# A change to a kernel

A Trainium2 kernel in raw Bass. Each change is traced through the code before it is run; then its result is given, and at the end why.

## The inputs

From the reference program:

~~~python
D_MODEL = 1024
BATCH = 1
SEQ = 256
DEPTH = 1
NORM_EPS = 1e-6
N_MOD = 6
MLA_HEADS = 8
MLA_Q_LORA = 768
MLA_KV_LORA = 256
MLA_NOPE = 64
MLA_ROPE = 32
MLA_QK = MLA_NOPE + MLA_ROPE
MLA_VDIM = 64
MLA_WIDTH = MLA_HEADS * MLA_VDIM
ROPE_THETA = 10000.0
ATTN_QBLOCK = 128
MOBA_HEADS = 8
MOBA_HDIM = 64
MOBA_WIDTH = MOBA_HEADS * MOBA_HDIM
MOBA_BLOCK = 256
MOBA_TOPK = 3
MOBA_QBLOCK = 32
D_MIX = MLA_WIDTH + MOBA_WIDTH
IN_WIDTHS = (MLA_Q_LORA, MLA_KV_LORA, MLA_ROPE, MOBA_WIDTH, MOBA_WIDTH, MOBA_WIDTH)
D_IN = sum(IN_WIDTHS)
REL_BUCKETS = 32
REL_MAX_DIST = 1024
PEER_NKEYS = 128
PEER_EXPERTS = PEER_NKEYS * PEER_NKEYS
PEER_HEADS = 8
PEER_TOPK = 16
PEER_DKEY = 128
PEER_HALF = PEER_DKEY // 2
PEER_TBLOCK = 128
kernel_name = "hymba_mla_moba_peer_adaln_layer"
_drawn_inputs = setup_inputs
def setup_inputs(seed: int = 0) -> dict:
    key = jax.random.key(seed)
    ks = jax.random.split(key, 20)
    f32 = jnp.float32
    def nrm(k, shape, scale):
        return jax.random.normal(k, shape, f32) * scale
    def gain(k, shape):
        return 1.0 + 0.02 * jax.random.normal(k, shape, f32)
    L, D = DEPTH, D_MODEL
    offset = jax.random.randint(ks[2], (BATCH, 1), 0, 1024, dtype=jnp.int32)
    return {
        "x": nrm(ks[0], (BATCH, SEQ, D), 1.0),
        "c": nrm(ks[1], (BATCH, D), 1.0),
        "positions": (jnp.arange(SEQ, dtype=jnp.int32)[None, :] + offset).astype(jnp.int32),
        "w_ada": nrm(ks[3], (L, D, N_MOD * D), 0.5 * D ** -0.5),
        "b_ada": nrm(ks[4], (L, N_MOD * D), 0.02),
        "g_mix": gain(ks[5], (L, D)),
        "w_in": nrm(ks[6], (L, D, D_IN), D ** -0.5),
        "g_qa": gain(ks[7], (L, MLA_Q_LORA)),
        "w_uq": nrm(ks[8], (L, MLA_Q_LORA, MLA_HEADS * MLA_QK), MLA_Q_LORA ** -0.5),
        "g_kva": gain(ks[9], (L, MLA_KV_LORA)),
        "w_ukv": nrm(ks[10], (L, MLA_KV_LORA, MLA_HEADS * (MLA_NOPE + MLA_VDIM)), MLA_KV_LORA ** -0.5),
        "rel_bias": nrm(ks[11], (REL_BUCKETS, MOBA_HEADS), 0.5),
        "w_out": nrm(ks[12], (L, D_MIX, D), D_MIX ** -0.5),
        "g_ffn": gain(ks[13], (L, D)),
        "w_pq": nrm(ks[14], (L, D, PEER_HEADS * PEER_DKEY), D ** -0.5),
        "peer_keys": nrm(ks[15], (L, PEER_HEADS, 2, PEER_NKEYS, PEER_HALF), PEER_HALF ** -0.5),
        "peer_u": nrm(ks[16], (L, PEER_EXPERTS, D), D ** -0.5),
        "peer_v": nrm(ks[17], (L, PEER_EXPERTS, D), PEER_HEADS ** -0.5),
        "g_final": gain(ks[18], (D,)),
    }
def setup_inputs(seed=0):
    import zlib
    import numpy as np
    out = dict(_drawn_inputs(seed))
    spreads = {}
    factors = {'b_ada': 3.813, 'g_mix': 8.0, 'g_qa': 8.0, 'g_kva': 8.0, 'g_ffn': 6.344, 'g_final': 2.914}
    for name, (base, spread) in spreads.items():
        noise = np.random.default_rng([zlib.crc32(name.encode()), seed]).standard_normal(out[name].shape)
        drawn = base * np.exp(spread * noise) if base else spread * noise
        out[name] = __import__('jax').numpy.asarray(drawn.astype(out[name].dtype))
    for name, factor in factors.items():
        out[name] = (out[name] * factor).astype(out[name].dtype)
    return out
~~~

## The kernel

This version passes the check below. Parts that the changes do not touch are left out, as marked.

~~~python
from contextlib import ExitStack
import numpy as np
import concourse.bass as bass
from concourse import mybir
F32 = mybir.dt.float32
F32R = mybir.dt.float32r
BF16 = mybir.dt.bfloat16
I32 = mybir.dt.int32
U32 = mybir.dt.uint32
ALU = mybir.AluOpType
ACT = mybir.ActivationFunctionType
AX = mybir.AxisListType
P = 128
T = 256
TT = T // P
D = 1024
KD = D // P
EPS = 1e-6
Q_LORA, KV_LORA = 768, 256
CQ, CKV = Q_LORA // P, KV_LORA // P
HEADS = 8
NOPE, ROPE, HDIM = 64, 32, 64
MLA_SCALE = float((NOPE + ROPE) ** -0.5)
MOBA_SCALE = float(HDIM ** -0.5)
PAIRS = HEADS // 2
NKEYS = 128
PH = 8
TOPK = 16
GT = 8
GROUPS = T // GT
ACT_ROWS = 6
LAST_U = 28
BLOCKS = NKEYS
LOWEST = -3.0e38
MASKED = -1.0e30
THETA = 10000.0
SH_A, SC_A, GT_A, SH_F, SC_F, GT_F = (KD * i for i in range(6))
ADA = 6 * KD
ADA_FIRST = 2 * KD
ADA_BESIDE = 2 * KD
ADA_RING = ADA - ADA_BESIDE
V_B, V_GMIX, V_GQA, V_GKVA, V_GFFN = 0, 48, 56, 62, 64
V_INV, V_SGN, V_EPS = 72, 73, 74
NVEC = 76
TWO_PI = 2.0 * np.pi
# ... lines 46 to 49 left out
ROUND = 12582912.0
PI_IN = 3.1415925
HALF_PI = float(np.float32(np.pi / 2))
TILES = ([("cq", i) for i in range(CQ)] + [("ckv", i) for i in range(CKV)] + [("kr", 0), ("kr", 1)]
         + [("mq", i) for i in range(PAIRS)] + [("mk", i) for i in range(PAIRS)]
         + [("mv", i) for i in range(TT)]
         + [("qn", i) for i in range(PAIRS)] + [("qr", i) for i in range(4)]
         + [("kn", i) for i in range(PAIRS)] + [("v", i) for i in range(TT)])
Z_TILES = TILES.index(("qn", 0))
Z_CHUNKS, UQ_CHUNKS = 22, 8
CHUNKS = Z_CHUNKS + UQ_CHUNKS + 2
POOL_LOWS = [c for c in range(CHUNKS) if c % 3 == 2]
def last_chunk(n):
    kind, i = TILES[n]
    if kind == "mv":
        return Z_CHUNKS - 1
    if kind in ("qn", "qr"):
        return Z_CHUNKS + i + (PAIRS if kind == "qr" else 0)
    if kind in ("kn", "v"):
        return CHUNKS - 2 + (kind == "v")
    return n
DVE_READS = ("cq", "ckv", "kr", "qr")
ACT_READS = ("mq", "mk", "mv", "qn", "kn", "v")
def tile_no(kind, i=0):
    return TILES.index((kind, i))
def dve_reads(n):
    return sum(kind in DVE_READS for kind, _ in TILES[:n + 1])
def act_reads(n):
    return sum(kind in ACT_READS for kind, _ in TILES[:n + 1])
def build(nc, consts, vecs, c_row, positions, xT, w_ada, w_in, w_uq, w_ukv, rel, w_out, w_pq, keys, u_tab, v_tab,
          g_final, out):
    base = (nc.sbuf_base + 63) // 64 * 64
    def place(name, at, shape, dt=F32):
        return nc.alloc_sbuf_tensor_at(name, shape, dt, offset=base + 4 * at)
    AG = place("AG", 0, [P, BLOCKS, T])
    W_IN = place("W_IN", 0, [P, 22, KD, P])
    W_UQ = place("W_UQ", 22528, [P, 8, CQ, P])
    W_UKV = place("W_UKV", 28672, [P, 2, D])
    W_INL = place("W_INL", 0, [P, Z_CHUNKS, D], F32R)
    W_UQL = place("W_UQL", 22528, [P, UQ_CHUNKS, CQ * P], F32R)
    W_UKVL = place("W_UKVL", 28672, [P, 2, D], F32R)
    WUH = place("WUH", 4608, [P, 2, CQ * P], F32R)
    SILU = place("SILU", 30720, [P, D])
    BT = place("BT", 22528, [P, HEADS, T])
    QN = place("QN", 0, [P, HEADS, T])
    QR = place("QR", 2048, [P, HEADS, T])
    OT = place("OT", 4096, [P, KD, T])
    OTL = place("OTL", 4096, [P, KD, T], F32R)
    RT = place("RT", 4096, [P, 2, T])
    W_OP = place("W_OP", 6144, [P, KD + PH, D])
    W_OPL = place("W_OPL", 6144, [P, KD + PH, D], F32R)
    W_OPH = place("W_OPH", 28672, [P, 2, D], F32R)
    KEYS = place("KEYS", 24576, [P, PH, 2 * NKEYS])
    SC = place("SC", 28672, [P, TT * PH, 2, NKEYS])
    TI = place("TI", 24576, [P, TT * PH, 2, TOPK])
    BEST = place("BEST", 25088, [P, TT * PH, TOPK])
    POS = place("POS", 25344, [P, TT * PH, TOPK], U32)
    WK = place("WK", 25600, [P, 2, 2, NKEYS])
    CAND = place("CAND", 26112, [P, 2, TOPK, TOPK])
    TV = place("TV", 26624, [P, 2, 2, TOPK])
    TIU = place("TIU", 26688, [P, 2, 2, TOPK], U32)
    BV = place("BV", 26752, [P, 2, TOPK])
    PU = place("PU", 26784, [P, 2, TOPK], U32)
    AIU = place("AIU", 25600, [P, 2, TT * PH, TOPK], U32)
    AIF = place("AIF", 26112, [P, 2, TT * PH, TOPK])
    EQ = place("EQ", 26880, [P, 4, TOPK, TOPK])
    GSUM = place("GSUM", 27904, [P, TT * PH])
    GREC = place("GREC", 27920, [P, TT * PH])
    XT = place("XT", 32768, [P, KD, T])
    HT = place("HT", 34816, [P, KD, T])
    HTL = place("HTL", 34816, [P, KD, T], F32R)
    OTH = place("OTH", 34816, [P, KD, T], F32R)
    OHI = place("OHI", 34816, [P, 2, GT, P])
    DIAG = place("DIAG", 34816, [P, KD, P])
    WH = place("WH", 34816, [P, 2, T], F32R)
    WL = place("WL", 35328, [P, 2, T], F32R)
    QM = place("QM", 36864, [P, HEADS, T])
    H2H = place("H2H", 36864, [P, KD, T], F32R)
    X1 = place("X1", 36864, [P, TT, D])
    ANG = place("ANG", 38912, [P, 3, T])
    KM = place("KM", 38912, [P, PAIRS, T])
    KN = place("KN", 39936, [P, PAIRS, T])
    H2L = place("H2L", 38912, [P, KD, T], F32R)
    GTB = place("GTB", 38912, [P, D])
    GFB = place("GFB", 39936, [P, D])
    VM = place("VM", 40960, [P, TT, 512])
    VN = place("VN", 41984, [P, TT, 512])
    QP = place("QP", 40960, [P, PH, T])
    GTOK = place("GTOK", 40960, [P, TT * PH, TOPK])
    ITOK = place("ITOK", 41216, [P, 2, TT * PH, TOPK])
    RANKED = place("RANKED", 41728, [P, 3, T])
# ... lines 141 to 144 left out
    BESIDE = (place("BESIDE0", 39936, [P, D]), place("BESIDE1", 41984, [P, D]), place("BESIDE2", 31744, [P, D]))
    RING = place("RING", 43008, [P, 4, D])
    HTH = place("HTH", 43008, [P, KD, T], F32R)
    WZH = place("WZH", 45056, [P, 2, D], F32R)
    WVH = place("WVH", 34816, [P, 2, D], F32R)
    CQH = place("CQH", 49152, [P, CQ + CKV, T], F32R)
    CQL = place("CQL", 47104, [P, CQ + CKV, T], F32R)
    CQT = place("CQT", 47104, [P, CQ + CKV, T])
    S = place("S", 47104, [P, 2, 2, T])
    PR = place("PR", 48128, [P, 2, 2, T])
    HI = place("HI", 47104, [P, 2, D], F32R)
    OHJ = place("OHJ", 47104, [P, 2, GT, P])
    AWAY = place("AWAY", 49152, [P, 2, GT, P])
    SQ = place("SQ", 49152, [P, KD, T])
    PT = place("PT", 49152, [P, 2, 2, 2, P])
    LO = place("LO", 49152, [P, 2, D], F32R)
    EPI = place("EPI", 47104, [P, TT, 2, D])
    KR = place("KR", 51200, [P, T])
    COS = place("COS", 51456, [P, T])
    SIN = place("SIN", 51712, [P, T])
    RSTD = place("RSTD", 51968, [P, T])
    CONST = place("CONST", 52224, [P, 512])
    IDENT, IOTA, MASK = CONST[:, 0:128], CONST[:, 128:256], CONST[:, 256:512]
    ONES = place("ONES", 52736, [P, P])
    VEC = place("VEC", 52864, [P, NVEC])
    MOD = place("MOD", 52952, [P, ADA])
    GAIN1 = place("GAIN1", 53000, [P, KD])
    GAIN2 = place("GAIN2", 53008, [P, KD])
    NMAX = place("NMAX", 53040, [P, 2, 2])
    SUM = place("SUM", 53048, [P, 2, 2])
    REC = place("REC", 53056, [P, 2, 2])
    SSQ = place("SSQ", 53064, [P, 3, TT])
    with ExitStack() as ctx:
        PS = ctx.enter_context(nc.psum_tensor("PS", [P, 8, 512], F32))
        def sem(name):
            return ctx.enter_context(nc.semaphore(name))
# ... lines 181 to 211 left out
        S_BANK = (4, 5, 2, 3)
        UNITS = [(g, qt) for g in range(2 * PAIRS) for qt in range(TT)]
        WIN_SPLIT = [0, 1, 2, 4, 6, 8, 10, 12, 14, 16, 18, 20, 22]
        def win_part(c):
            return [c < b for b in WIN_SPLIT[1:]].index(True)
        @block.sync
        def _(sp):
            sp.dma_start(SILU[:], c_row.partition_broadcast(P)).then_inc(s_c, 16)
            def load_ada(c):
                if c >= 4 and c != ADA_FIRST + ADA_BESIDE + c % 4:
                    sp.wait_ge(s_ada, c - 3)
                sp.dma_start(RING[:, c % 4, :], w_ada[c]).then_inc(s_ring[c % 4], 16)
            def load_in(c):
                sp.dma_start(W_IN[:, c].rearrange("p k n -> p (k n)"), w_in[:, c * D:(c + 1) * D])\
                  .then_inc(s_win[win_part(c)], 16)
# ... lines 227 to 234 left out
            def load_beside(c):
                if c >= ADA_FIRST + 3:
                    sp.wait_ge(s_ada, c - 2)
                sp.dma_start(BESIDE[c % 3][:], w_ada[c]).then_inc(s_beside[c % 3], 16)
# ... lines 239 to 252 left out
            for a in range(3):
                load_beside(ADA_FIRST + Z_CHUNKS - 9 + a)
            sp.wait_ge(s_tile, Z_TILES)
            for c in range(ADA_FIRST + ADA_BESIDE, ADA):
                load_ada(c)
            for j in range(4):
                sp.wait_ge(s_ada, ADA - 3 + j)
                sp.dma_start(RING[:, j, :], u_tab[j]).then_inc(s_ring[j], 16)
            with sp.Fori(1, BLOCKS // 4) as i:
# ... lines 262 to 279 left out
        def z_parts(c):
            if c < Z_CHUNKS:
                return W_IN[:, c].rearrange("p k n -> p (k n)"), WZH[:, c % 2, :], W_INL[:, c, :]
            c -= Z_CHUNKS
            if c < UQ_CHUNKS:
                return W_UQ[:, c].rearrange("p k n -> p (k n)"), WUH[:, c % 2, :], W_UQL[:, c, :]
            return W_UKV[:, c - UQ_CHUNKS, :], WVH[:, c % 2, :], W_UKVL[:, c - UQ_CHUNKS, :]
        @block.gpsimd
        def _(pool):
            nc.gpsimd.memset(ONES[:], 1.0).then_inc(s_ones, 1)
            nc.gpsimd.memset(QM[:], 0.0).then_inc(s_zero, 1)
            for c in POOL_LOWS:
                pool.wait_ge(s_zh, c + 1)
                a, h, to = z_parts(c)
                nc.gpsimd.tensor_tensor(to, a, h.bitcast(F32), ALU.subtract).then_inc(s_zlp, 1)
                if c == 17:
                    for k in range(CQ + CKV):
                        pool.wait_ge(s_lath, k + 1)
                        nc.gpsimd.tensor_tensor(CQL[:, k, :], CQT[:, k, :], CQH[:, k, :].bitcast(F32), ALU.subtract)\
                          .then_inc(s_latl, 1)
                if c == POOL_LOWS[1]:
                    pool.wait_ge(s_tile, 4)
                    nc.gpsimd.memset(QN[:], 0.0).then_inc(s_zeroq, 1)
                    nc.gpsimd.memset(QR[:], 0.0).then_inc(s_zeroq, 1)
            for g in range(2 * PAIRS):
                pool.wait_ge(s_oth, g + 1)
                nc.gpsimd.tensor_tensor(OTL[:, g, :], OT[:, g, :], OTH[:, g, :].bitcast(F32), ALU.subtract)\
                  .then_inc(s_otl, 1)
                if g == 2 * PAIRS - 2:
                    pool.wait_ge(s_wh, 1)
                    nc.gpsimd.tensor_tensor(W_OPL[:, 0, :], W_OP[:, 0, :], W_OPH[:, 0, :].bitcast(F32), ALU.subtract)\
                      .then_inc(s_wlp, 1)
        @block.scalar
        def _(act):
            act.wait_ge(s_c, 16)
            nc.scalar.activation(SILU[:], SILU[:], ACT.Silu).then_inc(s_silu, 1)
            act.wait_ge(s_x, 16)
            for k in range(KD):
                nc.scalar.activation(SQ[:, k, :], XT[:, k, :], ACT.Square).then_inc(s_sq, 1)
            def root(n, width, bank, to):
                act.wait_ge(s_ssq, n + 1)
                nc.scalar.activation(to[:], PS[:, bank, 0:T], ACT.Sqrt, bias=VEC[:, V_EPS:V_EPS + 1],
                                     scale=1.0 / width).then_inc(s_root, 1)
            act.wait_ge(s_vec, 16)
            root(0, D, 5, RSTD)
            def z_high(c):
                if c < 2:
                    act.wait_ge(s_ada, ADA_FIRST)
                if c < Z_CHUNKS:
                    part = win_part(c)
                    act.wait_ge(s_win[part], 16 * (WIN_SPLIT[part + 1] - WIN_SPLIT[part]))
                elif c < CHUNKS - 2:
                    act.wait_ge(s_wuq[(c - Z_CHUNKS) // 4], 16)
                else:
                    act.wait_ge(s_wukv, 16)
                src, to, _ = z_parts(c)
                if Z_CHUNKS - 4 <= c - 2 < Z_CHUNKS - 1:
                    act.wait_ge(s_mv, c - 2 - (Z_CHUNKS - 4) + 1)
                elif c >= 2:
                    act.wait_ge(s_tile, [last_chunk(n) for n in range(len(TILES))].index(c - 2) + 1
                                if c - 2 != Z_CHUNKS - 1 else Z_TILES)
                nc.scalar.copy(to, src).then_inc(s_zh, 1)
            def latent_high(k):
                act.wait_ge(s_lat, k + 1)
                nc.scalar.copy(CQH[:, k, :], CQT[:, k, :]).then_inc(s_lath, 1)
            def load_out(c):
                src, ready = (w_out, s_wout) if c < KD else (w_pq, s_wpq)
                act.dma_start(W_OP[:, c, :], src[:, c % KD].rearrange("p k n -> p (k n)")).then_inc(ready[c % KD // 4], 16)
            z_high(0)
            act.wait_ge(s_gain, 1)
            act.wait_ge(s_xn, KD)
            for k in range(KD):
                nc.scalar.activation(HTH[:, k, :], HT[:, k, :], ACT.Identity, scale=GAIN1[:, k:k + 1],
                                     bias=MOD[:, SH_A + k:SH_A + k + 1]).then_inc(s_hh, 1)
            z_high(1)
            for n, (kind, i) in enumerate(TILES):
                bank = n % 4
                for c in range(last_chunk(n - 1) + 3 if n else 2, min(last_chunk(n) + 3, CHUNKS)):
                    z_high(c)
                if kind in ACT_READS:
                    act.wait_ge(s_tile, n + 1)
                if kind in ("cq", "ckv"):
                    act.wait_ge(s_dread, n + 1)
                    nc.scalar.activation(SQ[:, n, :], CQT[:, n, :], ACT.Square).then_inc(s_sq, 1)
                elif kind in ("mq", "qn"):
                    to = QM if kind == "mq" else QN
                    act.wait_ge(s_zero if kind == "mq" else s_zeroq, 1)
                    nc.scalar.copy(to[0:64, 2 * i, :], PS[0:64, bank, 0:T])
                    nc.scalar.copy(to[64:128, 2 * i + 1, :], PS[64:128, bank, 0:T]).then_inc(s_aread, 1)
                elif kind in ("mk", "kn"):
                    nc.scalar.copy((KM if kind == "mk" else KN)[:, i, :], PS[:, bank, 0:T]).then_inc(s_aread, 1)
                elif kind in ACT_READS:
                    nc.scalar.copy((VM if kind == "mv" else VN)[:, i, :], PS[:, bank, :]).then_inc(s_aread, 1)
                if n == Z_TILES:
                    act.wait_ge(s_ada, ADA_FIRST + ADA_BESIDE)
                if n == 6:
                    act.wait_ge(s_ang, 1)
                    nc.scalar.activation(SIN[:], ANG[:, 1, :], ACT.Sin).then_inc(s_trig, 1)
                    nc.scalar.activation(COS[:], ANG[:, 2, :], ACT.Sin).then_inc(s_trig, 1)
                if n == 9:
                    act.wait_ge(s_xn, KD)
                    root(1, Q_LORA, 4, RSTD)
                if n == 13:
                    act.wait_ge(s_lat, CQ)
                    root(2, KV_LORA, 5, RSTD)
                if Z_TILES <= n < Z_TILES + KD:
                    load_out(n - Z_TILES)
                if n == len(TILES) - 1:
                    act.dma_start(BT[:], rel).then_inc(s_bias, 16)
                if n == 14:
                    for k in range(CQ):
                        latent_high(k)
                if n == 16:
                    for k in range(CQ, CQ + CKV):
                        latent_high(k)
            def high(c):
                act.wait_ge((s_wout if c < KD else s_wpq)[c % KD // 4], 64)
                if 2 <= c < KD + 2:
                    act.wait_ge(s_y, c - 1)
                elif c >= KD + 2:
                    act.wait_ge(s_q, c - KD - 1)
                nc.scalar.copy(W_OPH[:, c % 2, :], W_OP[:, c, :]).then_inc(s_wh, 1)
            N = len(UNITS)
            for step in range(N + 3):
                if 5 <= step < 5 + KD:
                    load_out(KD + step - 5)
                elif step == 5 + KD:
                    act.dma_start(KEYS[:], keys).then_inc(s_keys, 16)
                if step < N:
                    u, b = step, step % 2
                    W = P * (UNITS[u][1] + 1)
                    act.wait_ge(s_nm, u + 1)
                    if u >= 2:
                        act.wait_ge(s_t, u - 1)
                    for j in range(2):
                        ins = nc.scalar.activation(PR[:, b, j, 0:W], S[:, b, j, 0:W], ACT.Exp,
                                                   bias=NMAX[:, b, j:j + 1], accum_out=SUM[:, b, j:j + 1])
                    ins.then_inc(s_p, 1)
                if 2 <= step < N + 2:
                    u, b = step - 2, step % 2
                    nb = UNITS[u][1] + 1
                    act.wait_ge(s_t, u + 1)
                    if u >= 2:
                        act.wait_ge(s_o, u - 1)
                    nc.scalar.copy(PT[:, b, :, 0:nb, :],
                                   PS[:, 6 + b, 0:2 * nb * P].rearrange("p (j n q) -> p j n q", j=2, n=nb))\
                      .then_inc(s_pt, 1)
                if step >= 3:
                    u, b = step - 3, (step - 3) % 2
                    g, qt = UNITS[u]
                    act.wait_ge(s_o, u + 1)
                    nc.scalar.copy(OT[0:64, g, qt * P:(qt + 1) * P], PS[0:64, b, 0:P])
                    nc.scalar.copy(OT[64:128, g, qt * P:(qt + 1) * P], PS[64:128, b, P:2 * P]).then_inc(s_ot, 1)
                    if qt == TT - 1:
                        act.wait_ge(s_ot, u + 1)
                        nc.scalar.copy(OTH[:, g, :], OT[:, g, :]).then_inc(s_oth, 1)
                if step in (N - 4, N):
                    act.wait_ge(s_tile, len(TILES))
                    high(step // N)
            for d in range(KD):
                high(d + 2)
                act.wait_ge(s_x1, d + 1)
                nc.scalar.activation(SQ[:, d, :], XT[:, d, :], ACT.Square).then_inc(s_sq, 1)
            root(3, D, 4, RSTD)
            for k in range(KD):
                act.wait_ge(s_h2, k + 1)
                nc.scalar.activation(H2H[:, k, :], HT[:, k, :], ACT.Identity, bias=MOD[:, SH_F + k:SH_F + k + 1])\
                  .then_inc(s_h2h, 1)
            for h in range(PH):
                act.wait_ge(s_q, h + 1)
                if h < PH - 2:
                    high(KD + 2 + h)
                nc.scalar.copy(QP[:, h, :], PS[:, h % 4, 0:T]).then_inc(s_qc, 1)
            def u_step(j, at, first=False):
                act.wait_ge(s_ring[j], at * 4 + (ADA_RING * 4 + 16))
                if not first or j >= 2:
                    act.wait_ge(s_umm, at + j - 1)
                nc.scalar.copy(HI[:, j % 2, :], RING[:, j, :]).then_inc(s_uh, 1)
                if not first or j >= 2:
                    nc.scalar.activation(AG[:, bass.ds(at + j - 2, 1), :].rearrange("p o t -> p (o t)"),
                                         PS[:, (j + 2) % 4, 0:T], ACT.Gelu).then_inc(s_gelu, 1)
            u_step(0, 0, first=True)
            u_step(1, 0, first=True)
            for n in range(TT * PH):
                act.wait_ge(s_k, n + 1)
                nc.scalar.copy(SC[:, n].rearrange("p a b -> p (a b)"), PS[:, 4 + n % 4, 0:T]).then_inc(s_sc, 1)
            for j in (2, 3):
                u_step(j, 0, first=True)
            with act.Fori(1, 24) as i:
                for j in range(4):
                    u_step(j, i * 4)
            act.wait_ge(s_best, 1)
            nc.scalar.activation(GTOK[:], GTOK[:], ACT.Exp).then_inc(s_gexp, 1)
            with act.Fori(24, BLOCKS // 4) as i:
                for j in range(4):
                    u_step(j, i * 4)
            for b in range(BLOCKS - 2, BLOCKS):
                act.wait_ge(s_umm, b + 1)
                nc.scalar.activation(AG[:, b, :], PS[:, b % 4, 0:T], ACT.Gelu).then_inc(s_gelu, 1)
            def away(j, g):
                for t in range(ACT_ROWS):
                    ins = nc.scalar.activation(AWAY[:, j, t, :], IOTA, ACT.Abs, bias=RANKED[:, 1, bass.ds(g * GT + t, 1)])
                ins.then_inc(s_away, 1)
            def onehot_i(j, g):
                act.wait_ge(s_away, g + 1)
                nc.scalar.activation(OHI[:, j, 0:ACT_ROWS], AWAY[:, j, 0:ACT_ROWS], ACT.Relu, scale=-1.0, bias=1.0)\
                  .then_inc(s_ohi, 1)
            act.wait_ge(s_ranked, 3)
            away(0, 0)
            onehot_i(0, 0)
            away(1, 1)
            for b in range(4):
                act.wait_ge(s_x1t, b + 1)
                nc.scalar.copy(X1[:, b // 2, (b % 2) * 512:(b % 2 + 1) * 512], PS[:, b, :]).then_inc(s_x1c, 1)
            with act.Fori(1, GROUPS // 2) as i:
                for j in range(2):
                    act.wait_ge(s_ohi, i * 2 + j - 1)
                    away(j, i * 2 + j)
# ... lines 498 to 501 left out
            def v_step(j, at, first=False):
                act.wait_ge(s_ring[j], at * 4 + ((ADA_RING + BLOCKS) * 4 + 16))
                if not first or j >= 2:
                    act.wait_ge(s_vmm, at + j - 1)
                if first and j == 0:
                    act.wait_ge(s_gmm, GROUPS)
                nc.scalar.copy(HI[:, j % 2, :], RING[:, j, :]).then_inc(s_vh, 1)
                if first and j == 0:
                    act.wait_ge(s_gated, GROUPS)
                nc.scalar.copy(WH[:, j % 2, :], AG[:, bass.ds(at + j, 1), :].rearrange("p o t -> p (o t)"))\
                  .then_inc(s_vh, 1)
            for j in range(4):
                v_step(j, 0, first=True)
            with act.Fori(1, BLOCKS // 4) as i:
                for j in range(4):
                    v_step(j, i * 4)
            for tt in range(TT):
                act.wait_ge(s_e2, tt + 1)
                nc.scalar.activation(EPI[:, tt, 0, :], EPI[:, tt, 1, :], ACT.Square,
                                     accum_out=SSQ[:, 0, tt:tt + 1]).then_inc(s_e3, 1)
            act.wait_ge(s_e3, TT)
            nc.scalar.activation(SSQ[:, 1, :], SSQ[:, 0, :], ACT.Sqrt, bias=VEC[:, V_EPS:V_EPS + 1],
                                 scale=1.0 / D).then_inc(s_e4, 1)
        @block.vector
        def _(dve):
            V = nc.vector
            done = [0]
            def step(ins):
                ins.then_inc(s_d, 1)
                done[0] += 1
                dve.wait_ge(s_d, done[0])
            def ada(c):
                if ADA_FIRST <= c < ADA_FIRST + ADA_BESIDE:
                    dve.wait_ge(s_beside[c % 3], 16 * ((c - ADA_FIRST) // 3 + 1))
                    w = BESIDE[c % 3][:]
                else:
                    dve.wait_ge(s_ring[c % 4], 16 * ((c if c < ADA_FIRST else c - ADA_BESIDE) // 4 + 1))
                    w = RING[:, c % 4, :]
                V.tensor_tensor_reduce(w, w, SILU[:], 1.0, 0.0, ALU.mult, ALU.add, MOD[:, c:c + 1]).then_inc(s_ada, 1)
            dve.wait_ge(s_silu, 1)
            for c in range(12):
                ada(c)
            dve.wait_ge(s_root, 1)
            step(V.reciprocal(RSTD[:], RSTD[:]))
            for k in range(KD):
                V.tensor_tensor(HT[:, k, :], XT[:, k, :], RSTD[:], ALU.mult).then_inc(s_xn, 1)
            for c in range(12, ADA_FIRST):
                ada(c)
            dve.wait_ge(s_ada, ADA_FIRST)
            step(V.tensor_tensor(MOD[:, 0:ADA_FIRST], MOD[:, 0:ADA_FIRST], VEC[:, V_B:V_B + ADA_FIRST], ALU.add))
            V.scalar_tensor_tensor(out=GAIN1[:], in0=MOD[:, SC_A:SC_A + KD], scalar=1.0,
                                   in1=VEC[:, V_GMIX:V_GMIX + KD], op0=ALU.add, op1=ALU.mult).then_inc(s_gain, 1)
            dve.wait_ge(s_gain, 1)
            dve.wait_ge(s_xn, KD)
            def z_low(c):
                if c not in POOL_LOWS:
                    dve.wait_ge(s_zh, c + 1)
                    a, h, to = z_parts(c)
                    V.tensor_tensor(to, a, h.bitcast(F32), ALU.subtract).then_inc(s_zl, 1)
            for k in range(KD + 1):
                if k < KD:
                    dve.wait_ge(s_hh, k + 1)
                    V.tensor_scalar(HT[:, k, :], HT[:, k, :], GAIN1[:, k:k + 1], MOD[:, SH_A + k:SH_A + k + 1],
                                    ALU.mult, ALU.add).then_inc(s_h, 1)
                if k >= 1:
                    dve.wait_ge(s_h, k)
                    V.tensor_tensor(HTL[:, k - 1, :], HT[:, k - 1, :], HTH[:, k - 1, :].bitcast(F32), ALU.subtract)\
                     .then_inc(s_hl, 1)
            z_low(0)
            z_low(1)
            rotated = [0]
            def rotate(n, i):
                a, b = PS[:, n % 4, 0:T], PS[:, (n + 1) % 4, 0:T]
                dve.wait_ge(s_tile, n + 2)
                dve.wait_ge(s_rope, 1 + rotated[0])
                V.tensor_tensor(RT[:, 0, :], a, COS[:], ALU.mult).then_inc(s_dread, 1)
                V.tensor_tensor(RT[:, 1, :], b, SIN[:], ALU.mult).then_inc(s_dread, 1)
                dve.wait_ge(s_dread, dve_reads(n + 1))
                if i is None:
                    V.tensor_tensor(KR[:], RT[:, 0, :], RT[:, 1, :], ALU.add).then_inc(s_rope, 1)
                else:
                    for h in range(4):
                        r = slice(32 * h, 32 * h + 32)
                        ins = V.tensor_tensor(QR[r, 4 * i + h, :], RT[r, 0, :], RT[r, 1, :], ALU.add)
                    ins.then_inc(s_rope, 1)
                rotated[0] += 1
            def latent(k):
                gain = V_GQA + k if k < CQ else V_GKVA + k - CQ
                V.scalar_tensor_tensor(out=CQT[:, k, :], in0=CQT[:, k, :], scalar=VEC[:, gain:gain + 1], in1=RSTD[:],
                                       op0=ALU.mult, op1=ALU.mult).then_inc(s_lat, 1)
            LATENTS = {11: (0, 1, 2), 12: (3, 4, 5), 14: (6, 7)}
            made = ADA_FIRST
            for n, (kind, i) in enumerate(TILES):
                if kind in ("cq", "ckv"):
                    dve.wait_ge(s_tile, n + 1)
                    V.tensor_copy(CQT[:, n, :], PS[:, n % 4, 0:T]).then_inc(s_dread, 1)
                    if n == 5:
                        dve.wait_ge(s_vec, 16)
                        dve.wait_ge(s_pos, 16)
                        step(V.tensor_copy(ANG[:, 1, :], ANG[:, 0, :].bitcast(I32)))
                        step(V.tensor_scalar(ANG[:, 0, :], ANG[:, 1, :], VEC[:, V_INV:V_INV + 1], None, ALU.mult))
                        step(V.tensor_scalar(ANG[:, 1, :], ANG[:, 0, :], 1.0 / TWO_PI, ROUND, ALU.mult, ALU.add))
                        step(V.tensor_scalar(ANG[:, 1, :], ANG[:, 1, :], ROUND, None, ALU.subtract))
                        for c in (C1, C2, C3):
                            step(V.scalar_tensor_tensor(out=ANG[:, 0, :], in0=ANG[:, 1, :], scalar=-c, in1=ANG[:, 0, :],
                                                        op0=ALU.mult, op1=ALU.add))
                        step(V.tensor_scalar(ANG[:, 1, :], ANG[:, 0, :], PI_IN, -PI_IN, ALU.min, ALU.max))
                        step(V.scalar_tensor_tensor(out=ANG[:, 2, :], in0=ANG[:, 1, :], scalar=-1.0, in1=ANG[:, 1, :],
                                                    op0=ALU.mult, op1=ALU.max))
                        V.tensor_scalar(ANG[:, 2, :], ANG[:, 2, :], -1.0, HALF_PI, ALU.mult, ALU.add).then_inc(s_ang, 1)
                elif kind == "kr" and i == 0:
                    dve.wait_ge(s_trig, 2)
                    V.tensor_scalar(SIN[:], SIN[:], VEC[:, V_SGN:V_SGN + 1], None, ALU.mult).then_inc(s_rope, 1)
                    dve.wait_ge(s_rope, 1)
                    dve.wait_ge(s_const, 16)
                    rotate(n, None)
                elif kind == "qr" and i % 2 == 0:
                    if i == 0:
                        dve.wait_ge(s_zeroq, 2)
                    rotate(n, i // 2)
                for c in range(last_chunk(n - 1) + 3 if n else 2, min(last_chunk(n) + 3, CHUNKS)):
                    z_low(c)
                if n == 10:
                    dve.wait_ge(s_root, 2)
                    step(V.reciprocal(RSTD[:], RSTD[:]))
                if n == 14:
                    dve.wait_ge(s_root, 3)
                    step(V.reciprocal(RSTD[:], RSTD[:]))
                for k in LATENTS.get(n, ()):
                    latent(k)
                if n >= 2 and n != 18 and made < ADA - KD:
                    ada(made)
                    made += 1
            N = len(UNITS)
            def low_part(c):
                dve.wait_ge(s_wh, c + 1)
                V.tensor_tensor(W_OPL[:, c, :], W_OP[:, c, :], W_OPH[:, c % 2, :].bitcast(F32), ALU.subtract)\
                 .then_inc(s_wl, 1)
            for at in range(N + 1):
                if at < N:
                    u, b = at, at % 2
                    g, qt = UNITS[u]
                    W = P * (qt + 1)
                    dve.wait_ge(s_s, u + 1)
                    if u >= 2:
                        dve.wait_ge(s_p, u - 1)
                    if g == PAIRS and qt == 0:
                        dve.wait_ge(s_bias, 16)
                        V.tensor_tensor(BT[:], BT[:], MASK.unsqueeze(1).broadcast_to([P, HEADS, T]), ALU.add)\
                         .then_inc(s_mask, 1)
                        dve.wait_ge(s_mask, 1)
                    if g < PAIRS:
                        V.scalar_tensor_tensor(out=S[:, b, :, 0:W],
                                               in0=PS[:, S_BANK[u % 4], 0:2 * W].rearrange("p (j k) -> p j k", j=2),
                                               scalar=MLA_SCALE,
                                               in1=MASK[:, T - W:T].unsqueeze(1).broadcast_to([P, 2, W]),
                                               op0=ALU.mult, op1=ALU.add).then_inc(s_sm, 1)
                    else:
                        h = 2 * (g - PAIRS)
                        V.scalar_tensor_tensor(out=S[:, b, :, 0:W],
                                               in0=PS[:, S_BANK[u % 4], 0:2 * W].rearrange("p (j k) -> p j k", j=2),
                                               scalar=MOBA_SCALE, in1=BT[:, h:h + 2, T - W:T],
                                               op0=ALU.mult, op1=ALU.add).then_inc(s_sm, 1)
                    dve.wait_ge(s_sm, u + 1)
                    V.tensor_reduce(NMAX[:, b, :], S[:, b, :, 0:W], AX.X, ALU.max, negate=True).then_inc(s_nm, 1)
                    if at % 2 == 1:
                        ada(made + at // 2)
                if at >= 1:
                    u, b = at - 1, (at - 1) % 2
                    W = P * (UNITS[u][1] + 1)
                    dve.wait_ge(s_p, u + 1)
                    step(V.reciprocal(REC[:, b, :], SUM[:, b, :]))
                    for j in range(2):
                        ins = V.tensor_scalar(PR[:, b, j, 0:W], PR[:, b, j, 0:W], REC[:, b, j:j + 1], None, ALU.mult)
                    ins.then_inc(s_pn, 1)
            dve.wait_ge(s_ada, ADA)
            step(V.tensor_tensor(MOD[:, ADA_FIRST:ADA], MOD[:, ADA_FIRST:ADA],
                                 VEC[:, V_B + ADA_FIRST:V_B + ADA], ALU.add))
            step(V.scalar_tensor_tensor(out=GAIN2[:], in0=MOD[:, SC_F:SC_F + KD], scalar=1.0,
                                        in1=VEC[:, V_GFFN:V_GFFN + KD], op0=ALU.add, op1=ALU.mult))
            low_part(1)
            for d in range(KD):
                dve.wait_ge(s_y, d + 1)
                V.scalar_tensor_tensor(out=XT[:, d, :], in0=PS[:, d % 4, 0:T],
                                       scalar=MOD[:, GT_A + d:GT_A + d + 1], in1=XT[:, d, :],
                                       op0=ALU.mult, op1=ALU.add).then_inc(s_x1, 1)
                low_part(d + 2)
            dve.wait_ge(s_root, 4)
            step(V.reciprocal(RSTD[:], RSTD[:]))
            for k in range(KD):
                V.scalar_tensor_tensor(out=HT[:, k, :], in0=XT[:, k, :], scalar=GAIN2[:, k:k + 1], in1=RSTD[:],
                                       op0=ALU.mult, op1=ALU.mult).then_inc(s_h2, 1)
            for k in range(KD):
                dve.wait_ge(s_h2h, k + 1)
                V.scalar_tensor_tensor(out=H2L[:, k, :], in0=HT[:, k, :], scalar=MOD[:, SH_F + k:SH_F + k + 1],
                                       in1=H2H[:, k, :].bitcast(F32), op0=ALU.add, op1=ALU.subtract).then_inc(s_h2l, 1)
            for h in range(PH - 2):
                low_part(KD + 2 + h)
            def low(j, at):
                dve.wait_ge(s_uh, at + j + 1)
                V.tensor_tensor(LO[:, j % 2, :], RING[:, j, :], HI[:, j % 2, :].bitcast(F32), ALU.subtract)\
                 .then_inc(s_ul, 1)
            PAIR = range(2)
            HALVES = [(a, p) for a in PAIR for p in range(2)]
            STEPS = 37
            with dve.Fori(0, TT * PH // 2) as w:
                count = [0]
                def ranked(ins):
                    ins.then_inc(s_tk, 1)
                    count[0] += 1
                def settled(steps):
                    dve.wait_ge(s_tk, w * STEPS + (count[0] - steps))
                    V.sem_inc(s_held, 1)
                low(0, w * 8)
                dve.wait_ge(s_sc, TT * PH)
                for a in PAIR:
                    ranked(V.tensor_copy(WK[:, a], SC[:, bass.ds(w * 2 + a, 1)].rearrange("p o a b -> p (o a) b")))
                for n, (a, p) in enumerate(HALVES):
                    if n % 2 == 0:
                        settled(1)
                    ranked(V.max(TV[:, a, p, 0:8], WK[:, a, p, :]))
                low(1, w * 8)
# ... lines 724 to 769 left out
                STEPS_DONE = count[0]
# ... lines 771 to 821 left out
            def onehot_j(j, g):
                for t in range(ACT_ROWS, GT):
                    V.tensor_scalar(OHI[:, j, t, :], IOTA, RANKED[:, 2, bass.ds(g * GT + t, 1)], None, ALU.is_equal)
                dve.wait_ge(s_z, g + 1)
                V.scalar_tensor_tensor(out=OHJ[:, j], in0=PS[:, 2 * j:2 * j + 2, :].rearrange("p b (t i) -> p (b t) i", i=P),
                                       scalar=0.0, in1=RANKED[:, 0, bass.ds(g * GT, GT)].unsqueeze(2).broadcast_to([P, GT, P]),
                                       op0=ALU.is_equal, op1=ALU.mult).then_inc(s_ohj, 1)
            def gated(j, g):
                a = AG[:, :, bass.ds(g * GT, GT)]
                V.tensor_tensor(a, PS[:, 4 + 2 * j:6 + 2 * j, :].rearrange("p b (t i) -> p i (b t)", i=P), a, ALU.mult)\
                 .then_inc(s_gated, 1)
# ... lines 833 to 844 left out
            def v_low(j, at):
                dve.wait_ge(s_vh, at * 2 + (2 * j + 2))
                V.tensor_tensor(LO[:, j % 2, :], RING[:, j, :], HI[:, j % 2, :].bitcast(F32), ALU.subtract)\
                 .then_inc(s_vl, 1)
                V.tensor_tensor(WL[:, j % 2, :], AG[:, bass.ds(at + j, 1), :].rearrange("p o t -> p (o t)"),
                                WH[:, j % 2, :].bitcast(F32), ALU.subtract).then_inc(s_e1, 1)
# ... lines 851 to 867 left out
        def _(pe):
            mm = nc.tensor.matmul
            def sum_squares(bank, first, count):
                for k in range(count):
                    ins = mm(PS[:, bank, 0:T], ONES[:], SQ[:, first + k, :], start=(k == 0), stop=(k == count - 1))
                ins.then_inc(s_ssq, 1)
# ... lines 874 to 876 left out
            def wait_low(c):
                if c in POOL_LOWS:
                    pe.wait_ge(s_zlp, POOL_LOWS.index(c) + 1)
                else:
                    pe.wait_ge(s_zl, c + 1 - sum(p < c for p in POOL_LOWS))
# ... lines 882 to 899 left out
            def moving_in_parts(o, c, wh, wl, hi, lo, tt, at, count, first, last):
                t = slice(tt * P, (tt + 1) * P)
                pe.wait_ge(s_zh, c + 1)
                for k in range(count):
                    w = wh[:, k * 512:(k + 1) * 512]
                    mm(o, hi[:, at + k, t], w, start=(first and k == 0), stop=False)
                    mm(o, lo[:, at + k, t], w, start=False, stop=False)
                wait_low(c)
                for k in range(count):
                    ins = mm(o, hi[:, at + k, t], wl[:, k * 512:(k + 1) * 512], start=False, stop=(last and k == count - 1))
                return ins
            for n, (kind, i) in enumerate(TILES):
# ... lines 912 to 918 left out
                if kind in ("qn", "qr"):
                    wh = WUH[:, c % 2, :].rearrange("p (k n) -> p k n", k=CQ)
                    wl = W_UQL[:, c - Z_CHUNKS, :].rearrange("p (k n) -> p k n", k=CQ)
                    ins = stationary_in_parts(o, c, wh, wl, CQH[:, 0:CQ], CQL[:, 0:CQ], CQ)
                elif kind == "kn":
                    r = slice(i * CKV * P, (i + 1) * CKV * P)
                    wh = WVH[:, c % 2, r].rearrange("p (k n) -> p k n", k=CKV)
                    wl = W_UKVL[:, 0, r].rearrange("p (k n) -> p k n", k=CKV)
                    ins = stationary_in_parts(o, c, wh, wl, CQH[:, CQ:], CQL[:, CQ:], CKV)
                elif kind == "v":
                    ins = moving_in_parts(PS[:, bank, :], c, WVH[:, c % 2, :], W_UKVL[:, 1, :], CQH, CQL, i, CQ, CKV, True, True)
                elif kind == "mv" and i == 0:
                    for q in range(4):
                        for tt in range(TT):
# ... lines 933 to 936 left out
                        if q < 3:
                            ins.then_inc(s_mv, 1)
                elif kind != "mv":
                    wh = WZH[:, c % 2, :].rearrange("p (k n) -> p k n", k=KD)
                    wl = W_INL[:, c, :].rearrange("p (k n) -> p k n", k=KD)
# ... lines 942 to 948 left out
            N = len(UNITS)
            pe.wait_ge(s_aread, act_reads(len(TILES) - 1))
            pe.wait_ge(s_rope, 4)
            def scores(u):
                g, qt = UNITS[u]
                W = P * (qt + 1)
# ... lines 955 to 1013 left out
            def square(k):
                pe.wait_ge(s_sq, KD + CQ + CKV + k + 1)
                ins = mm(PS[:, 4, 0:T], ONES[:], SQ[:, k, :], start=(k == 0), stop=(k == KD - 1))
                if k == KD - 1:
                    ins.then_inc(s_ssq, 1)
# ... lines 1019 to 1041 left out
            def u_block(j, at, first=False):
                pe.wait_ge(s_uh, at + j + 1)
                if not first:
                    pe.wait_ge(s_gelu, at + j - 3)
                hi = HI[:, j % 2, :].rearrange("p (k e) -> p k e", k=KD)
# ... lines 1047 to 1080 left out
            def differences(j, g, tt):
                for q in range(2):
                    o = PS[:, 2 * j + q, :]
                    at = bass.ds(g * GT + (4 * q - tt * P), 4)
                    mm(o, J16[:, tt, :], ID16[:, at].unsqueeze(2).broadcast_to([P, 4, P]), start=True, stop=False)
                    ins = mm(o, ONE16[:], NI16[:].unsqueeze(1).broadcast_to([P, 4, P]), start=False, stop=True)
                ins.then_inc(s_z, 1)
            def gate_block(j, g):
                pe.wait_ge(s_ohi, g + 1)
                pe.wait_ge(s_ohj, g + 1)
                for t in range(GT):
                    ins = mm(PS[:, 4 + 2 * j + t // 4, (t % 4) * P:(t % 4 + 1) * P], OHJ[:, j, t, :], OHI[:, j, t, :],
                             start=True, stop=True)
                ins.then_inc(s_gmm, 1)
# ... lines 1095 to 1139 left out
def t5_bucket(n):
    nf = np.maximum(n, 16).astype(np.float32)
    large = 16 + (np.log(nf / np.float32(16)) / np.float32(np.log(64.0)) * np.float32(16)).astype(np.int32)
    return np.where(n < 16, n, np.minimum(large, 31))
def kernel(x, c, positions, w_ada, b_ada, g_mix, w_in, g_qa, w_uq, g_kva, w_ukv, rel_bias, w_out, g_ffn, w_pq,
# ... lines 1145 to 1148 left out
    A = np.asarray
    def cols(v):
        return A(v).reshape(-1, P).T
    def stationary(w):
        k, n = w.shape
        return w.reshape(k // P, P, n // P, P).transpose(1, 2, 0, 3)
# ... lines 1155 to 1173 left out
    order = np.concatenate([np.arange(kr0), np.tile(kr0 + np.arange(ROPE), 4), np.tile(kr0 + swap, 4),
# ... lines 1175 to 1183 left out
    heads = np.arange(HEADS)[:, None] * 128
    kn = A(w_ukv)[0][:, (heads + np.arange(64)).ravel()]
    vv = A(w_ukv)[0][:, (heads + 64 + np.arange(64)).ravel()]
    w_ukv_k = np.concatenate([stationary(kn).reshape(P, -1),
                              vv.reshape(CKV, P, 512).transpose(1, 0, 2).reshape(P, -1)], axis=1)
    distance = np.maximum(P + np.arange(P)[:, None] - np.arange(T)[None, :], 0)
# ... lines 1190 to 1194 left out
    arrays = {
        "consts": consts, "vecs": vecs, "c_row": f(A(c)[0]), "positions": f(A(positions)[0].astype(np.int32)),
        "xT": f(A(x)[0].reshape(T, KD, P).transpose(2, 1, 0)),
        "w_ada": f(A(w_ada)[0].T.reshape(ADA, P, D)),
        "w_in": f(w_in_k), "w_uq": f(w_uq_k), "w_ukv": f(w_ukv_k), "rel": rel,
        "w_out": f(stationary(A(w_out)[0])), "w_pq": f(stationary(A(w_pq)[0])), "keys": keys,
# ... lines 1201 to 1205 left out
    aps = [nc.dram_tensor(n, a.shape, mybir.dt.from_np(a.dtype), kind="ExternalInput").ap() for n, a in arrays.items()]
    out = nc.dram_tensor("out", (T, D), F32, kind="ExternalOutput").ap()
# ... lines 1208 to 1211 left out
~~~

## The check

Each version is built for the chip and then run in the instruction-level simulator with its race detector on. The run must end, and the outputs must be finite and agree with the reference within bounds. A version can fail by a data race, a semaphore race, a deadlock, NaN or inf, wrong values, a read of memory that it has not written, or a refusal by the build. The simulator fills memory that was never written with NaN and refuses most reads of bytes that still belong to an earlier tile.

## Change 1, to the kernel above

~~~diff
--- before.py
+++ after.py
@@ -370,7 +370,7 @@
                     nc.scalar.copy((KM if kind == "mk" else KN)[:, i, :], PS[:, bank, 0:T]).then_inc(s_aread, 1)
                 elif kind in ACT_READS:
                     nc.scalar.copy((VM if kind == "mv" else VN)[:, i, :], PS[:, bank, :]).then_inc(s_aread, 1)
-                if n == Z_TILES:
+                if n == tile_no("kn") - 1:
                     act.wait_ge(s_ada, ADA_FIRST + ADA_BESIDE)
                 if n == 6:
                     act.wait_ge(s_ang, 1)
@@ -382,8 +382,6 @@
                 if n == 13:
                     act.wait_ge(s_lat, CQ)
                     root(2, KV_LORA, 5, RSTD)
-                if Z_TILES <= n < Z_TILES + KD:
-                    load_out(n - Z_TILES)
                 if n == len(TILES) - 1:
                     act.dma_start(BT[:], rel).then_inc(s_bias, 16)
                 if n == 14:
@@ -401,9 +399,9 @@
                 nc.scalar.copy(W_OPH[:, c % 2, :], W_OP[:, c, :]).then_inc(s_wh, 1)
             N = len(UNITS)
             for step in range(N + 3):
-                if 5 <= step < 5 + KD:
-                    load_out(KD + step - 5)
-                elif step == 5 + KD:
+                if step < N:
+                    load_out(step)
+                if step == N - 1:
                     act.dma_start(KEYS[:], keys).then_inc(s_keys, 16)
                 if step < N:
                     u, b = step, step % 2
@@ -590,6 +588,7 @@
                 V.scalar_tensor_tensor(out=CQT[:, k, :], in0=CQT[:, k, :], scalar=VEC[:, gain:gain + 1], in1=RSTD[:],
                                        op0=ALU.mult, op1=ALU.mult).then_inc(s_lat, 1)
             LATENTS = {11: (0, 1, 2), 12: (3, 4, 5), 14: (6, 7)}
+            ADA_NONE = (5, 6, 18, 20, 21)
             made = ADA_FIRST
             for n, (kind, i) in enumerate(TILES):
                 if kind in ("cq", "ckv"):
@@ -629,7 +628,7 @@
                     step(V.reciprocal(RSTD[:], RSTD[:]))
                 for k in LATENTS.get(n, ()):
                     latent(k)
-                if n >= 2 and n != 18 and made < ADA - KD:
+                if n >= 2 and n not in ADA_NONE and made < ADA - KD:
                     ada(made)
                     made += 1
             N = len(UNITS)
~~~

### Trace

**Step 1. The diff.**
- H1: the ACT wait `s_ada >= ADA_FIRST + ADA_BESIDE` (32) moves from n == 20 to n == `tile_no("kn") - 1`. It touches the BESIDE, KN and VN regions.
- H2: `load_out(0..7)` leaves the tile loop (W_OP, s_wout).
- H3: `load_out(step)` runs for step 0..15, and the KEYS load moves from step 13 to step 15 (s_wout, s_wpq, s_keys).
- H4: `ADA_NONE = (5, 6, 18, 20, 21)` is added on DVE.
- H5: the `ada(made)` calls skip those n (s_ada, s_beside, s_ring, MOD).

**Step 2. Numbers.** Tiles: cq 0-5, ckv 6-7, kr 8-9, mq 10-13, mk 14-17, mv 18-19, qn 20-23, qr 24-27, kn 28-31, v 32-33. So Z_TILES = 20 and `tile_no("kn")` = 28; the wait sits at the end of n = 27. Its default `i=0` makes the call legal. ADA = 48; BESIDE serves c 16..31, the ring 32..47.

**Step 3. Does DVE still make every ada exactly once?** The bound is `made < ADA - KD` = 40.
- n = 2, 3, 4 give 16, 17, 18.
- n = 7..17 give 19..29.
- n = 19 gives 30 and n = 22 gives 31.
- n = 23..30 give 32..39.

Then `made` is 40, and n = 31..33 add nothing. In attention, `ada(made + at // 2)` for odd at in 1..15 gives 40..47. All 48 are made, in ascending order, so the s_ada count equals the index plus one as before.

**Step 4. What did the H1 wait guard?** In 4-byte columns:
- BESIDE0 39936..40960 lies on KN 39936..40960.
- BESIDE1 41984..43008 lies on VN 41984..43008.
- BESIDE2 31744..32768 starts just past SILU and has no tile-phase owner; SC takes it later.

The first ACT write of KN is at n = 28, `KN[:, i, :]`, and VN follows at 32. The wait for 32 at the end of n = 27 precedes both, and s_ada 32 means ada(31), the last BESIDE reader and in-place writer, has completed. ACT writes at n = 20..27 go to QN (0..2048) and, through `z_high`, to WUH (4608..6144) and WVH (34816..36864). None touches BESIDE. The late wait covers its whole duty.

**Step 5. Can the moved wait deadlock with the later ada(31)?** DVE reaches ada(31) at n = 22, after `z_low` for c in range(26, 27), that is c = 26 (a POOL_LOWS entry, so no wait). The preceding z_low(25) at n = 21 needs s_zh 26, from ACT's z_high(25) at n = 21. All are ahead of ACT's n = 27. DVE waits at n = 20..22 contain no rotation, the next being at n = 24. So ada(31) comes before anything that needs ACT past 27. At the old location, n = 20, z_high(25) would have been behind the wait; the move fits the new schedule.

**Step 6. SP's BESIDE loads.** `load_beside(c)` waits `s_ada >= c - 2` for c >= 19. The final three, 29, 30 and 31, need 27, 28 and 29. DVE has s_ada 30 after n = 17. The interleaving of load_in and load_beside is left out. The printed final index, `ADA_FIRST + Z_CHUNKS - 9 + a`, suggests beside 16 + (c - 9) follows load_in(c), which cannot be proven from the printed lines. Under that reading, load_in(13) sits behind beside(19), which needs s_ada 17; DVE has 19 from n = 4. Load_in(21) sits behind beside(27), needing 25. It serves z_high(20) at ACT n = 18, since 20 and 21 share a part. DVE's progress through n = 17 needs chunks up to 19 and yields 30. Two fewer early adas therefore leave several counts of slack.

**Step 7. Ring loads after `sp.wait_ge(s_tile, Z_TILES)`.** c = 32..35 equal `32 + c % 4`, so they have no s_ada wait. RING 43008..47104 covers HTH and WZH, whose tile readers ended with s_tile 20. DVE now wants ada(32) at n = 23, later than before. Load 36 waits s_ada 33, from n = 23, and ada(36) is at n = 27. Its ring wait is 16 * ((36 - 16) // 4 + 1) = 96 on slot 0, the sixth load of that slot. The counts are c = 0, 4, 8, 12, 32, 36: six. No cycle appears. Load 39 waits 36, given at n = 26; ada(39) is at n = 30.

**Step 8. W_OP writes in H3.** W_OP covers 6144..22528, over old W_IN chunks 6..21. PE's last readers are tiles below 20, and `act.wait_ge(s_tile, n + 1)` at n = 33 waits for 34 before any load. WUH ends at 6144, and OT 4096..6144 also ends there. BT starts at 22528. Step 15 writes 21504..22528. No live neighbour is hit.

**Step 9. W_OP readers.** `high(0)` is at step 12 and waits `s_wout[0] >= 64`; loads 0..3 were issued at steps 0..3. `high(1)` is at step 16. Loads 4..7 feed s_wout[1], 8..11 s_wpq[0] and 12..15 s_wpq[1]; each semaphore receives exactly four increments of 16. The Trainium skill's DMA page says only the full count shows the data landed; 64 is the full total of four, so later arrivals cannot substitute. Pool's read of W_OP[:, 0] waits s_wh 1, which follows high(0). DVE's `low_part` waits s_wh too. Thus no early read arises, and no high precedes the issue of its load.

**Step 10. KEYS at step 15.** KEYS 24576..26624 lies over old W_UQ, finished by s_tile 34, and past BT's end at 24576. It is issued once and s_keys still reaches 16. The key consumer on PE is left out, but a later issue of this load, with its completion semaphore, only delays it as long as ACT does not first need that consumer. ACT issues it without first needing that consumer: step 15 depends on s_nm, s_t and s_o from attention.

**Step 11. DVE neighbours after the removed adas.** Did an ada act as spacing for a dependent pair? At n = 5 the ANG chain uses `step`, and the last write signals s_ang to ACT. At n = 6 the following work is a CQT copy. At 20 and 21 only z_low with s_zh waits remains. `rotate` waits `dve_reads(n + 1)`; `latent` follows a stepped reciprocal. None relied on ada. PSUM banks are not touched by ada.

**Step 12. Weighing.** No fault was found. The riskiest access is ACT's KN write at n = 28 over BESIDE0, closed by the s_ada 32 wait at the end of n = 27. The residual risk is the unprinted SP interleaving, where a tighter dependence could hang. The forecast is a pass.

Verdict before the run: it passes the check (chance of passing: 91 in 100).

### Result

The version passed the check.

## Why change 1 passed

A near version deadlocked:

~~~text
DeadlockException: Deadlock detected!
simulate(): machine quiescent with 57 timeline(s) still parked — deadlock:
  core 0 I-1544: parked on SemWait { wait: SyncWait { sync_type: semaphore, id: 150, ant_name: Some("s_zh"), wait_mode: sem_ge_imm, wait_value: Some(26), wait_reg: None }, receive_overhead_ns: 7 }
  core 0 I-239: parked on SemWait { wait: SyncWait { sync_type: semaphore, id: 143, ant_name: Some("s_ada"), wait_mode: sem_ge_imm, wait_value: Some(33), wait_reg: None }, receive_overhead_ns: 0 }
[cut]
~~~

From that version to this one:

~~~diff
--- before.py
+++ after.py
@@ -371,5 +371,5 @@
                 elif kind in ACT_READS:
                     nc.scalar.copy((VM if kind == "mv" else VN)[:, i, :], PS[:, bank, :]).then_inc(s_aread, 1)
-                if n == Z_TILES:
+                if n == tile_no("kn") - 1:
                     act.wait_ge(s_ada, ADA_FIRST + ADA_BESIDE)
                 if n == 6:
~~~

The change makes the last BESIDE reduction late. With `ADA_NONE`, DVE calls `ada` at n = 2..4, 7..17, 19 and 22 for c = 16..31, so `s_ada` reaches 32 only at n = 22. Before that call, at n = 21, DVE runs `z_low(25)`, which waits `dve.wait_ge(s_zh, c + 1)`, that is 26. ACT supplies it from `z_high(25)` at its own n = 21.

The near version kept `if n == Z_TILES:`, so ACT waited for `s_ada` 32 at the end of n = 20, in front of `z_high(25)`. ACT needed DVE's n = 22 and DVE needed ACT's n = 21. The message shows a wait on `s_zh` for 26, likely DVE's `z_low(25)`. The parked `s_ada` wait for 33 is likely SP's `load_ada(36)`, a victim further down.

`if n == tile_no("kn") - 1:` moves the wait to the end of n = 27, past `z_high(25)`. It still precedes the first KN write at n = 28, over BESIDE0, and the VN writes at 32, over BESIDE1. The rule comes from the code: each engine meets its waits in program order, and two waits must not each stand before the other's increment. In the kernel before the change, ada(31) was made at n = 17, so the wait at n = 20 was safe.

On a chip. No chip run of this version is shown, and a pass in the simulator leaves that open.

The trace in hindsight. The forecast was right. Step 5 decided it: it placed `z_low(25)` at DVE n = 21, ada(31) at n = 22, and noted that at the old location z_high(25) "would have been behind the wait", which is the cycle the near version ran into. Step 4 closed the other side, the KN and VN overlap with BESIDE. Step 6 rested on the left-out interleaving of SP's loads, as it said; the pass settles that no hang arises there in the simulator. Step 10 left PE's use of `s_keys` unseen, and the pass closes that doubt to the same extent.

To carry over. When work that raises a semaphore is moved later on one engine, find every wait that counts that work's increments and check that no increment the delayed work itself depends on stands behind that wait; then check that the wait still precedes the first overwrite it guards.
